# A change to a kernel

A Trainium2 kernel in raw Bass. Each change is traced through the code before it is run; then its result is given, and at the end why.

## The inputs

From the reference program:

~~~python
D_MODEL = 1024
BATCH = 1
SEQ = 512
DEPTH = 1
HEAD_DIM = 64
MOBA_HEADS = D_MODEL // (2 * HEAD_DIM)
DIFF_HEADS = D_MODEL // (4 * HEAD_DIM)
MOBA_WIDTH = MOBA_HEADS * HEAD_DIM
DIFF_QK_WIDTH = DIFF_HEADS * 2 * HEAD_DIM
DIFF_V_DIM = 2 * HEAD_DIM
DIFF_WIDTH = DIFF_HEADS * DIFF_V_DIM
MIX_WIDTH = MOBA_WIDTH + DIFF_WIDTH
IN_PROJ_WIDTH = 3 * MOBA_WIDTH + 2 * DIFF_QK_WIDTH + DIFF_WIDTH
MOBA_BLOCK = 256
MOBA_TOPK = 3
MOBA_QCHUNK = 32
DENSE_QBLOCK = 128
FFN_HIDDEN = ((8 * D_MODEL + 3 * 256 - 1) // (3 * 256)) * 256
ROPE_THETA = 10000.0
RMS_EPS = 1e-6
kernel_name = "hymba_moba_diffattn_swiglu"
_drawn_inputs = setup_inputs
def setup_inputs(seed: int = 0) -> dict:
    key = jax.random.key(seed)
    ks = jax.random.split(key, 17)
    f32 = jnp.float32
    def nrm(k, shape, scale):
        return jax.random.normal(k, shape, f32) * scale
    def gain(k, shape):
        return 1.0 + 0.02 * jax.random.normal(k, shape, f32)
    L = DEPTH
    return {
        "x": jax.random.normal(ks[0], (BATCH, SEQ, D_MODEL), f32),
        "attn_norm": gain(ks[1], (L, D_MODEL)),
        "w_in": nrm(ks[2], (L, D_MODEL, IN_PROJ_WIDTH), D_MODEL ** -0.5),
        "moba_q_norm": gain(ks[3], (L, HEAD_DIM)),
        "moba_k_norm": gain(ks[4], (L, HEAD_DIM)),
        "diff_q_norm": gain(ks[5], (L, HEAD_DIM)),
        "diff_k_norm": gain(ks[6], (L, HEAD_DIM)),
        "lambda_q1": nrm(ks[7], (L, HEAD_DIM), 0.1),
        "lambda_k1": nrm(ks[8], (L, HEAD_DIM), 0.1),
        "lambda_q2": nrm(ks[9], (L, HEAD_DIM), 0.1),
        "lambda_k2": nrm(ks[10], (L, HEAD_DIM), 0.1),
        "diff_subln": gain(ks[11], (L, DIFF_V_DIM)),
        "w_out": nrm(ks[12], (L, MIX_WIDTH, D_MODEL), MIX_WIDTH ** -0.5),
        "ffn_norm": gain(ks[13], (L, D_MODEL)),
        "w_gate": nrm(ks[14], (L, D_MODEL, FFN_HIDDEN), D_MODEL ** -0.5),
        "w_up": nrm(ks[15], (L, D_MODEL, FFN_HIDDEN), D_MODEL ** -0.5),
        "w_down": nrm(ks[16], (L, FFN_HIDDEN, D_MODEL), FFN_HIDDEN ** -0.5),
    }
def setup_inputs(seed=0):
    import zlib
    import numpy as np
    out = dict(_drawn_inputs(seed))
    spreads = {}
    factors = {'attn_norm': 2.757,
     'moba_q_norm': 8.0,
     'moba_k_norm': 8.0,
     'diff_q_norm': 4.857,
     'diff_k_norm': 4.754,
     'lambda_k1': 2.926,
     'lambda_q2': 7.528,
     'lambda_k2': 8.0,
     'diff_subln': 4.741,
     'ffn_norm': 4.152}
    for name, (base, spread) in spreads.items():
        noise = np.random.default_rng([zlib.crc32(name.encode()), seed]).standard_normal(out[name].shape)
        drawn = base * np.exp(spread * noise) if base else spread * noise
        out[name] = __import__('jax').numpy.asarray(drawn.astype(out[name].dtype))
    for name, factor in factors.items():
        out[name] = (out[name] * factor).astype(out[name].dtype)
    return out
~~~

## The kernel

This version passes the check below. Parts that the changes do not touch are left out, as marked.

~~~python
from contextlib import ExitStack
import concourse.bass as bass
from concourse import mybir
ALU = mybir.AluOpType
ACT = mybir.ActivationFunctionType
AX = mybir.AxisListType
F32 = mybir.dt.float32
F32R = mybir.dt.float32r
U32 = mybir.dt.uint32
P = 128
SEQ = 512
D = 1024
# ... lines 13 to 16 left out
TT = SEQ // P
# ... lines 18 to 23 left out
RSQRT_OPS = 9
# ... lines 25 to 30 left out
VISITS = ((0, 1), (2,), (3,))
NV = len(VISITS)
FIRST_HALF, SECOND_HALF = slice(0, D // 2), slice(D // 2, D)
# ... lines 34 to 41 left out
HALF = SEQ // 2
KTH = KT // 2
SLOTS = 4
# ... lines 45 to 57 left out
PLACE = {q: n for n, q in enumerate(ORDER)}
PRODUCTS = len(ORDER)
AGAIN = SLOTS
FIRST = ((4, 0, 0), (4, 1, 1), (5, 0, 2), (5, 1, 3), (2, 0, 0), (2, 1, 1), (3, 0, 2), (3, 1, 3))
SUM_ORDER = [(u, n) for u in range(1, UNITS) for n in (1, 2, 3, 4)]
SUM_AT = {s: n + 1 for n, s in enumerate(SUM_ORDER)}
def done(n):
    return n + AGAIN + 1
DOWN = ("P1", "P2", "P5", "P6", "P3", "P7", "P4")
CHUNKS = (UNITS + 1) // 2
STEPS = len(DOWN) * CHUNKS
HOMES = {("B11", c): c for c in range(CHUNKS)} | {("B21", c): 6 + c for c in range(CHUNKS)} | {
    ("B22", c): (12, 13, 6, 7, 8, 9)[c] for c in range(CHUNKS)}
SUM_HALF = UNITS // 2 + 1
def step_at(q, c):
    return DOWN.index(q) * CHUNKS + c
def chunk_pairs(c):
    return min(2, UNITS - 2 * c)
def tenant(home, role):
    return 1 + (role == "B22" and home in (6, 7, 8, 9))
def build(nc, x, wt, vec, gain2, lams, ident_in, mask_in, cos_in, sin_in, out):
    with ExitStack() as ctx:
        cursor = [16512]
        def place(name, shape, dt, at=None):
            n = 4
            for s in shape[1:]:
                n *= s
            if at is None:
                at = cursor[0]
                cursor[0] += n
            return nc.alloc_sbuf_tensor_at(name, shape, dt, offset=at), at
        def sem(name):
            return ctx.enter_context(nc.semaphore(name))
        X, _ = place("residual", [P, TT, D], F32)
        RAW, _ = place("w_raw", [P, 4, D], F32)
# ... lines 93 to 99 left out
        QG, at_tmp = place("q_gained", [P, SEQ], F32)
        QR, _ = place("q_rotated", [P, SEQ], F32)
        QS, _ = place("q_roped", [P, SEQ], F32)
        KG, _ = place("k_gained", [P, SEQ], F32)
        KR, _ = place("k_rotated", [P, SEQ], F32)
        KS, _ = place("k_roped", [P, SEQ], F32)
        VT, _ = place("v_by_dim", [P, SEQ], F32)
# ... lines 107 to 112 left out
        WO, _ = place("w_out_parts", [P, 2, D], F32R, at_tmp)
        KB = 1024
# ... lines 115 to 117 left out
        SC, _ = place("h2_sum_parts", [P, 5, 2, KTH, HALF], F32R, r0 + SHIFT)
        LATE = [place(f"down_raw_{n}", [P, D], F32, r0 + (4 * n if n < 5 else 34) * KB)[0] for n in range(6)]
        SN, _ = place("hidden_sums", [P, UNITS, HALF], F32, r0 + 22 * KB)
# ... lines 121 to 124 left out
        HID, _ = place("hidden", [P, FT, SEQ], F32, r0 + 62 * KB + SHIFT)
        A1, _ = place("h2_first_parts", [P, 2, KT, HALF], F32R, r0 + 106 * KB + SHIFT)
        AR, _ = place("hidden_parts", [P, SLOTS, 2, SEQ], F32R, r0 + 106 * KB + 512)
# ... lines 128 to 130 left out
        VF, _ = place("v_turned", [P, TT, P], F32, r2)
        QF, _ = place("q_ready", [P, SEQ], F32, r2 + 8 * KB)
        KF, _ = place("k_ready", [P, SEQ], F32, r2 + 10 * KB)
        SQQ, _ = place("q_squared", [P, SEQ], F32, r2 + 16 * KB)
        SQK, _ = place("k_squared", [P, SEQ], F32, r2 + 18 * KB)
        MSR, _ = place("mean_square_rows", [P, 2, HALF], F32, r2 + 2 * KB)
        KBC, _ = place("k_rstd_spread", [P, TT, 2, HEAD], F32, r2 + 20 * KB)
        ON, _ = place("o_normed", [P, TT, P], F32, r2 + 22 * KB)
# ... lines 139 to 144 left out
        SR, _ = place("h2_sums", [P, 4, KTH, HALF], F32, r2 + 2 * KB + SHIFT)
        PT, _ = place("probsT", [P, 2, TT, SEQ], F32, r3)
        JUNK, _ = place("squares", [P, 2, D], F32, r3 + 16 * KB)
# ... lines 148 to 170 left out
        ps = ctx.enter_context(nc.psum_tensor("ps", [P, 8, SEQ], F32))
# ... lines 172 to 216 left out
        q_ev = sem("q_evacuated")
        k_ev = sem("k_evacuated")
        v_ev = sem("v_evacuated")
        q_rot = sem("q_rotated_in")
        k_rot = sem("k_rotated_in")
        q_step = sem("q_rope_step")
# ... lines 223 to 258 left out
        y_done = sem("down_rows")
        y_add = sem("output_added")
        stored = sem("stored")
# ... lines 262 to 298 left out
        def hidden_block(rows, tokens, first, count):
            f = 2 * first + rows
            qs = slice(tokens * HALF, (tokens + 1) * HALF)
            return HID[:, f:f + 2 * count - 1:2, qs]
# ... lines 303 to 308 left out
        def hidden_part(s, part):
            m = chunk_pairs(s % CHUNKS)
            return AR[:, s % SLOTS, part, 0:m * HALF].rearrange("p (f q) -> p f q", q=HALF)
# ... lines 312 to 320 left out
        def bank(q, u):
# ... lines 322 to 326 left out
        def _(sp):
            def load(g, slot, back):
                if back:
                    sp.wait_ge(w_lo, g - (back - 1))
                sp.dma_start(RAW[:, slot], wt[g]).then_inc(raw_in[slot], 16)
            def rotate(dst, src, evac, pool, done, p):
                sp.wait_ge(evac, p * 2 + 2)
                if from_(p, 1):
                    sp.wait_ge(pool, p * 3)
                for b in range(4):
                    sp.dma_start(dst[32 * b:32 * b + 32], src[32 * (b ^ 1):32 * (b ^ 1) + 32]).then_inc(done, 16)
            def load_half(j):
                sp.dma_start(RAW[:, j, FIRST_HALF], wt[j, :, FIRST_HALF]).then_inc(half_in[j], 16)
            def load_rest(j):
                sp.dma_start(RAW[:, j, SECOND_HALF], wt[j, :, SECOND_HALF]).then_inc(raw_in[j], 16)
            for t in range(TT):
                sp.dma_start(X[:, t], x[t]).then_inc(x_in[t], 16)
# ... lines 344 to 348 left out
            sp.dma_start(cosT[:], cos_in).then_inc(rope_in, 16)
            sp.dma_start(sinT[:], sin_in).then_inc(rope_in, 16)
            sp.dma_start(mask[:], mask_in).then_inc(misc_in, 16)
            sp.dma_start(LAM0[:], lams).then_inc(misc_in, 16)
            def pair_loads(p):
                load(p * 3 + 3, 0, 3)
                rotate(QR, QG, q_ev, q_step, q_rot, p)
# ... lines 356 to 359 left out
            with sp.Fori(1, PAIRS) as p:
# ... lines 361 to 364 left out
            def unit_load(u, role):
                n = ROLES.index(role)
                if u == 0:
                    sp.wait_ge(w_lo, G_FFN - 3 + n)
                elif u == 1:
                    sp.wait_ge(wo_s, 2 * TT)
                else:
                    last = {"B11": "Q1", "B21": "Q4", "B12": "Q7", "B22": "Q3"}[role] if u > 2 else role
                    sp.wait_ge(c_lo, PLACE[last, u - 2] + 1)
                    if role == "B11" and u > 2:
                        sp.wait_ge(sums_w, SUM_AT[u - 2, 1])
                g = G_FFN + 4 * u + (role in ("B12", "B22"))
                k = (role in ("B21", "B22")) * KTH * P
                sp.dma_start(unit_raw(u, role).rearrange("p (f n) -> p f n", f=2),
                             wt[g:g + 3:2, :, k:k + KTH * P].rearrange("f p n -> p f n")).then_inc(
                                 (raw_in, raw1_in)[u % 2][n], 16)
            def down_load(role, c):
                home = HOMES[role, c]
                if tenant(home, role) == 2:
                    sp.wait_ge(c_lo, PRODUCTS + step_at("P2", home - 6) + 1)
                elif home < 8:
                    u = UNITS - 2 + home // 4
                    last = ("Q1", "Q4", "Q7", "Q3")[home % 4]
                    sp.wait_ge(c_lo, PLACE[last, u] + 1)
                    if home % 4 == 0:
                        sp.wait_ge(sums_w, SUM_AT[u, 1])
                else:
                    sp.wait_ge(c_used, done(PRODUCTS - 1))
                sp.dma_start(down_raw(role, c).rearrange("p (f n) -> p f n", n=SEQ),
                             down_rows(role, c)).then_inc(down_raw_sem(role, c), 16)
            for u in range(UNITS):
                for role in ROLES:
                    unit_load(u, role)
                if u == 0:
                    sp.wait_ge(o_turn, PAIRS - MOBA_PAIRS)
                    sp.dma_start(G2[:], gain2).then_inc(gain2_in, 16)
            for role in ("B11", "B21", "B22"):
                for c in range(CHUNKS):
                    down_load(role, c)
            for n, (tt, half, added) in enumerate(((0, 0, 1), (1, 0, 1), (0, 1, 2), (1, 1, 2), (2, 1, 3), (3, 1, 3),
                                                   (2, 0, 4), (3, 0, 5))):
                sp.wait_ge(y_add, added)
                sp.dma_start(out[tt, :, half * SEQ:(half + 1) * SEQ],
                             X[:, tt, half * SEQ:(half + 1) * SEQ]).then_inc(stored, 16)
            sp.wait_ge(stored, 16 * 2 * TT)
        @block.gpsimd
        def _(pool):
            def add_to_sums(q, role, c):
                pool.wait_ge(c_lo, PRODUCTS + step_at(q, c) + 1)
                pool.dma_start(down_raw("B11", c).rearrange("p (f n) -> p f n", n=SEQ), down_rows(role, c),
                               accum_op=ALU.add).then_inc(tb_added[c], 16)
            for c in range(CHUNKS):
                add_to_sums("P1", "B12", c)
            for c in range(CHUNKS):
                add_to_sums("P5", "B22", c)
            for c in range(CHUNKS):
                add_to_sums("P6", "B21", c)
            for c in range(CHUNKS):
                pool.wait_ge(c_lo, PRODUCTS + step_at("P3", c) + 1)
                pool.dma_start(down_raw("B22", c).rearrange("p (f n) -> p f n", n=SEQ), down_rows("B12", c),
                               accum_op=ALU.add).then_inc(t3_added[c], 16)
        @block.scalar
        def _(act):
# ... lines 428 to 434 left out
            def out_hi(g):
                if g == RING3:
                    act.wait_ge(raw_in[3], 16)
                    act.wait_ge(q_step, 3 * PAIRS)
# ... lines 439 to 446 left out
            def product_hi(n):
                if n < SLOTS:
                    act.wait_ge(ring_used, 1)
                else:
                    act.wait_ge(c_used, done(n - SLOTS))
# ... lines 452 to 458 left out
                nc.scalar.activation(WH[:, n % SLOTS], product_source(n), ACT.Copy).then_inc(c_hi, 1)
            def evacuate(p, j, bank, SQ, G, ev, col, evs, o_used):
# ... lines 461 to 465 left out
                nc.scalar.activation(SQ[:], ps[:, bank], ACT.Square).then_inc(ev, 1)
                if from_(p, 1):
                    act.wait_ge(evs, p * 3)
                nc.scalar.activation(G[:], ps[:, bank], ACT.Copy, scale=VEC[:, bass.ds(p + col, 1)]).then_inc(ev, 1)
            def q_evac(p, o_used):
                evacuate(p, 0, 0, SQQ, QG, q_ev, Q_GAIN, q_step, o_used)
# ... lines 472 to 478 left out
            def mean_square_copy(p):
# ... lines 480 to 482 left out
                nc.scalar.activation(MSR[0:MS_ROWS], ps[0:MS_ROWS, 6:8, 0:HALF],
                                     ACT.Copy).then_inc(msr_ev, 1)
            def exps(t, v, moba):
                act.wait_ge(nb_s, t * NV + (v + 1))
                for qt in VISITS[v]:
                    W = (qt + 1) * P
                    at = score_at(qt)
                    for a in range(2):
# ... lines 491 to 496 left out
                        nc.scalar.activation(PR[qt % 2][:, a, 0:W], ps[:, 2 + a, at:at + W], ACT.Exp,
                                             bias=NB[:, i:i + 1], scale=RQ[:, i:i + 1],
                                             accum_out=SUM[:, i:i + 1]).then_inc(ex_s, 1)
            def pt_copy(t, qt, moba):
                for a in maps(moba):
# ... lines 502 to 504 left out
                    bank, at = 4 + (a if moba else qt % 2), turned_at(qt, moba)
                    nc.scalar.activation(PT[:, a, 0:qt + 1, qt * P:(qt + 1) * P],
                                         ps[:, bank, at:at + (qt + 1) * P].rearrange("p (k q) -> p k q", q=P),
                                         ACT.Copy).then_inc(pt_ev, 1)
            def o_squares(t):
                act.wait_ge(pv_s, t + 1)
                act.wait_ge(ms_s, min(t + 2, PAIRS) if isinstance(t, int) else t + 2)
                for qt in range(TT):
                    qs = slice(qt * P, (qt + 1) * P)
                    ins = nc.scalar.activation(SQQ[:, qs], ps[:, 6, qs], ACT.Square, accum_out=SO[:, qt:qt + 1])
# ... lines 515 to 522 left out
            def x_squares(t, before):
# ... lines 524 to 526 left out
                nc.scalar.activation(JUNK[:, 0], X[:, t], ACT.Square, accum_out=SS[:, t:t + 1]).then_inc(x_sq, 1)
# ... lines 528 to 532 left out
            def early_hi(j, half):
                act.wait_ge(half_in[j] if half == FIRST_HALF else raw_in[j], 16)
                ins = nc.scalar.activation(WH[:, j, half], RAW[:, j, half], ACT.Copy)
                ins.then_inc(half_hi if half == FIRST_HALF else w_hi, 1)
# ... lines 537 to 633 left out
            for n in range(SLOTS):
# ... lines 635 to 640 left out
            def first_hi(tt):
                act.wait_ge(h2r_s, tt + 1)
                qs = slice(tt * P, (tt + 1) * P)
                nc.scalar.activation(A1[:, 0, :, qs], H2R[:, :, qs], ACT.Copy).then_inc(a1_hi, 1)
            def second_hi(tt):
                act.wait_ge(h2r_s, tt + 1)
                qs, qr = slice((tt - 2) * P, (tt - 1) * P), slice(tt * P, (tt + 1) * P)
                nc.scalar.activation(SC[:, 3:5, 0, :, qs], H2R[:, :, qr].rearrange("p (b k) q -> p b k q", b=2),
# ... lines 649 to 652 left out
            def keep_q1(u):
# ... lines 654 to 656 left out
                nc.scalar.activation(C1[:], ps[:, bank("Q1", u)], ACT.Copy).then_inc(c1_s, 1)
            def keep_q16(u):
# ... lines 659 to 661 left out
                nc.scalar.activation(V2[u % 2][:], ps[:, bank("Q6", u)], ACT.Copy).then_inc(v2_s, 1)
            def keep_q167(u):
# ... lines 664 to 666 left out
                nc.scalar.activation(V3[:], ps[:, bank("Q7", u)], ACT.Copy).then_inc(v3_s, 1)
# ... lines 668 to 673 left out
            def silu_second(u):
                act.wait_ge(c_used, done(PLACE["Q4", u]))
                act.wait_ge(hid_s, 2 * u if u == 1 else 2 * u - 1)
                nc.scalar.activation(G1[:], ps[:, bank("Q4", u)], ACT.Silu).then_inc(sg1_s, 1)
            def down_hi(s):
                n, q, c = PRODUCTS + s, DOWN[s // CHUNKS], s % CHUNKS
                act.wait_ge(c_used, done(n - SLOTS))
# ... lines 681 to 686 left out
                nc.scalar.activation(WH[:, n % SLOTS, 0:chunk_pairs(c) * SEQ], down_source(q, c),
                                     ACT.Copy).then_inc(c_hi, 1)
            def hidden_hi(s):
                q, c = DOWN[s // CHUNKS], s % CHUNKS
                part = 1 if 2 * c + chunk_pairs(c) <= SUM_HALF else 2
                if s < SLOTS:
                    act.wait_ge(c_used, done(PLACE["Q2", UNITS - 1]))
                else:
                    act.wait_ge(c_used, done(PRODUCTS + s - SLOTS))
# ... lines 696 to 706 left out
            for tt in range(TT):
# ... lines 708 to 710 left out
                nc.scalar.activation(JUNK2[:], X[:, tt], ACT.Square, accum_out=S2[:, tt:tt + 1]).then_inc(s2_s, 1)
# ... lines 712 to 729 left out
            for n, (q, u) in enumerate(ORDER):
# ... lines 731 to 744 left out
                if n + SLOTS < PRODUCTS:
                    product_hi(n + SLOTS)
                else:
                    down_hi(n + SLOTS - PRODUCTS)
                    hidden_hi(n + SLOTS - PRODUCTS)
            for s in range(SLOTS, STEPS):
# ... lines 751 to 753 left out
        def _(dve):
# ... lines 755 to 757 left out
            def rsqrt(src, n, scale, chain, turn, eps=None):
                a, y, z = (v[:, 0:n] for v in (NA, NY, NZ))
                at = turn * RSQRT_OPS
                if eps is None:
                    step(nc.vector.tensor_scalar(a, src, scale, EPS, ALU.mult, ALU.add), chain, at + 1)
                else:
                    step(nc.vector.scalar_tensor_tensor(out=a, in0=src, scalar=scale, in1=eps, op0=ALU.mult,
                                                        op1=ALU.add), chain, at + 1)
                step(nc.vector.tensor_scalar(y.bitcast(U32), a.bitcast(U32), -0.5, float(RSQRT_MAGIC),
                                             ALU.mult, ALU.add), chain, at + 2)
                step(nc.vector.tensor_tensor(z, y, y, ALU.mult), chain, at + 3)
                step(nc.vector.scalar_tensor_tensor(out=z, in0=z, scalar=-0.5 * CUBIC, in1=a, op0=ALU.mult,
                                                    op1=ALU.mult), chain, at + 4)
                step(nc.vector.scalar_tensor_tensor(out=y, in0=z, scalar=1.5 * CUBIC, in1=y, op0=ALU.add,
                                                    op1=ALU.mult), chain, at + 5)
                step(nc.vector.scalar_tensor_tensor(out=z, in0=y, scalar=1.0 / CUBIC ** 2, in1=y, op0=ALU.mult,
                                                    op1=ALU.mult), chain, at + 6)
                step(nc.vector.tensor_tensor(z, z, a, ALU.mult), chain, at + 7)
                step(nc.vector.scalar_tensor_tensor(out=z, in0=z, scalar=-10.0 / 3.0, in1=z, op0=ALU.add,
                                                    op1=ALU.mult), chain, at + 8)
                step(nc.vector.scalar_tensor_tensor(out=y, in0=z, scalar=5.0, in1=y, op0=ALU.add, op1=ALU.mult),
                     chain, at + 9)
# ... lines 780 to 794 left out
            def product_lo(n):
                dve.wait_ge(c_hi, n + 1)
                nc.vector.tensor_tensor(WL[:, n % SLOTS], product_source(n), WH[:, n % SLOTS].bitcast(F32),
                                        ALU.subtract).then_inc(c_lo, 1)
            def scales(p):
# ... lines 800 to 806 left out
                for half in range(2):
                    spread = y[:, :, 1, half].rearrange("p (a j) -> p j a", a=2)
                    nc.vector.tensor_copy(KBC[:, 2 * half:2 * half + 2],
# ... lines 810 to 815 left out
            def rope_cos(p, G, S, ev, step):
                dve.wait_ge(ev, p * 2 + 2)
                nc.vector.tensor_tensor(S[:], G[:], cosT[:], ALU.mult).then_inc(step, 1)
            def rope_sin(p, R, S, ready, rot, step):
                dve.wait_ge(rot, p * 64 + 64)
                nc.vector.tensor_tensor(R[:], R[:], sinT[:], ALU.mult).then_inc(step, 1)
                dve.wait_ge(step, p * 3 + 2)
                nc.vector.tensor_tensor(ready[:], S[:], R[:], ALU.add).then_inc(step, 1)
            def q_rope(p):
                if from_(p, 1):
                    dve.wait_ge(sc_s, p * NV)
                rope_cos(p, QG, QS, q_ev, q_step)
                rope_sin(p, QR, QS, QF, q_rot, q_step)
            def k_rope_cos(p):
                rope_cos(p, KG, KS, k_ev, k_step)
            def k_rope_sin(p):
                rope_sin(p, KR, KS, KS, k_rot, k_step)
# ... lines 833 to 846 left out
            def maxima(t, v):
                n = t * NV + (v + 1)
                first, blocks = VISITS[v][0], len(VISITS[v])
                i = slice(2 * first, 2 * (first + blocks))
                at = P if v == 0 else first * P
                diagonal = ps[:, 2:4, at:at + blocks * P].rearrange("p a (b k) -> p a b k", b=blocks)
                dve.wait_ge(sc_s, n)
                nc.vector.tensor_tensor(diagonal, diagonal,
                                        mask[:].unsqueeze(1).unsqueeze(1).broadcast_to([P, 2, blocks, P]),
                                        ALU.add).then_inc(masked, 1)
                dve.wait_ge(masked, n)
                for qt in VISITS[v]:
                    s0 = score_at(qt)
                    ins = nc.vector.tensor_reduce(MX[:, 2 * qt:2 * qt + 2], ps[:, 2:4, s0:s0 + (qt + 1) * P], AX.X,
# ... lines 861 to 866 left out
            def norm(t, v, moba):
                first, blocks = VISITS[v][0], len(VISITS[v])
                i, last = 2 * first, 2 * (first + blocks)
                dve.wait_ge(ex_s, t * 8 + last)
                nc.vector.reciprocal(RS[:, i:last], SUM[:, i:last]).then_inc(rs_s, 1)
                dve.wait_ge(rs_s, t * NV + (v + 1))
                if not moba:
                    nc.vector.scalar_tensor_tensor(out=NL[:, first:first + blocks], in0=SUM[:, i:last:2], scalar=MLAM,
                                                   in1=RS[:, i + 1:last:2], op0=ALU.mult,
                                                   op1=ALU.mult).then_inc(lr_s, 1)
                    dve.wait_ge(lr_s, t * NV + (v + 1 - NV * MOBA_PAIRS))
                for qt in VISITS[v]:
# ... lines 879 to 884 left out
                    else:
                        nc.vector.scalar_tensor_tensor(out=p0, in0=p1, scalar=NL[:, qt:qt + 1], in1=p0, op0=ALU.mult,
                                                       op1=ALU.add).then_inc(pn_s, 1)
# ... lines 888 to 906 left out
            nc.vector.memset(QS[:, 0:P], 0.0).then_inc(zero_s, 1)
            dve.wait_ge(x_in[2], 16)
            nc.vector.scalar_tensor_tensor(out=JUNK[:, 1], in0=X[:, 2], scalar=1.0, in1=X[:, 2], op0=ALU.mult,
                                           op1=ALU.mult, accum_out=SS[:, 2:3]).then_inc(x_sq_dve, 1)
            dve.wait_ge(small_in, 16)
            def early_lo(j, half):
                if half == FIRST_HALF:
# ... lines 914 to 916 left out
                ins = nc.vector.tensor_tensor(WL[:, j, half], RAW[:, j, half], WH[:, j, half].bitcast(F32),
                                              ALU.subtract)
                ins.then_inc(half_lo if half == FIRST_HALF else w_lo, 1)
# ... lines 920 to 934 left out
            for half in range(2):
                nc.vector.tensor_scalar(EX.rearrange("p (a j s f) -> p f a j s", a=2, j=2, s=2)[:, half],
                                        NA[:, 2 * half:2 * half + 2].unsqueeze(1).unsqueeze(3).broadcast_to([P, 2, 2, 2]),
                                        EPS, None, ALU.mult).then_inc(ex_ready, 1)
            nc.vector.tensor_copy(XR, y).then_inc(xr_s, 1)
            dve.wait_ge(misc_in, 32)
            for j in range(2):
                step(nc.vector.tensor_tensor(LAM0[:, 2 * j * HEAD:(2 * j + 1) * HEAD],
                                             LAM0[:, 2 * j * HEAD:(2 * j + 1) * HEAD],
                                             LAM0[:, (2 * j + 1) * HEAD:(2 * j + 2) * HEAD], ALU.mult),
                     lam_step, j + 1)
                nc.vector.tensor_reduce(LP[:, j:j + 1], LAM0[:, 2 * j * HEAD:(2 * j + 1) * HEAD], AX.X,
                                        ALU.add).then_inc(lam_dot, 1)
            nc.vector.tensor_scalar(SUBG, VEC[:, 24:25], 1.0 - LAMBDA_INIT, None, ALU.mult)
            dve.wait_ge(lam_exp, 1)
            step(nc.vector.tensor_tensor(MLAM, LP[:, 3:4], LP[:, 2:3], ALU.subtract), lam_step, 3)
            nc.vector.tensor_scalar(MLAM, MLAM, -LAMBDA_INIT, None, ALU.add).then_inc(lam_s, 1)
            project_lo(0, 3)
            dve.wait_ge(rope_in, 32)
            q_rope(0)
            scales(0)
            k_rope_cos(0)
            k_rope_sin(0)
            k_norm(0)
            project_lo(0, 4)
            dve.wait_ge(lam_s, 1)
            maxima(0, 0)
            project_lo(1, 2)
            v_scale(0)
            norm(0, 0, True)
            maxima(0, 1)
            norm(0, 1, True)
            maxima(0, 2)
            project_lo(1, 3)
            norm(0, 2, True)
            q_rope(1)
            k_rope_cos(1)
# ... lines 972 to 976 left out
            with dve.Fori(1, MOBA_PAIRS) as t:
# ... lines 978 to 986 left out
                q_rope(t + 1)
                k_rope_cos(t + 1)
# ... lines 989 to 1002 left out
            q_rope(5)
            k_rope_cos(5)
# ... lines 1005 to 1008 left out
            with dve.Fori(MOBA_PAIRS + 1, PAIRS - 1) as t:
# ... lines 1010 to 1020 left out
                q_rope(t + 1)
                k_rope_cos(t + 1)
# ... lines 1023 to 1043 left out
            def add_residual(half, tt):
                dve.wait_ge(wo_s, TT * half + tt + 1)
                at = (slice(None), tt, slice(half * SEQ, (half + 1) * SEQ))
                nc.vector.tensor_tensor(X[at], ps[:, OUT_BANKS[half][tt]], X[at], ALU.add).then_inc(res, 1)
            def first_lo(tt):
                dve.wait_ge(a1_hi, tt + 1)
                qs = slice(tt * P, (tt + 1) * P)
                nc.vector.tensor_tensor(A1[:, 1, :, qs], H2R[:, :, qs], A1[:, 0, :, qs].bitcast(F32),
                                        ALU.subtract).then_inc(a1_lo, 1)
            def second_lo(tt):
                dve.wait_ge(a2_hi, tt - 1)
                qs, qr = slice((tt - 2) * P, (tt - 1) * P), slice(tt * P, (tt + 1) * P)
                nc.vector.tensor_tensor(SC[:, 3:5, 1, :, qs], H2R[:, :, qr].rearrange("p (b k) q -> p b k q", b=2),
                                        SC[:, 3:5, 0, :, qs].bitcast(F32), ALU.subtract).then_inc(a2_lo, 1)
            def sums(tt):
                dve.wait_ge(h2r_s, tt + 1)
                first, second = slice((tt - 2) * P, (tt - 1) * P), slice(tt * P, (tt + 1) * P)
                nc.vector.tensor_tensor(SR[:, 0, :, first], H2R[:, 0:KTH, second], H2R[:, KTH:KT, second],
                                        ALU.subtract).then_inc(sa_s, 1)
                dve.wait_ge(sa_s, tt - 1)
                nc.vector.tensor_tensor(SR[:, 1, :, first], SR[:, 0, :, first], H2R[:, 0:KTH, first],
                                        ALU.subtract).then_inc(ss2_s, 1)
            def sum_2():
                nc.vector.tensor_tensor(SR[:, 2], H2R[:, 0:KTH, 0:HALF], H2R[:, 0:KTH, HALF:SEQ],
                                        ALU.subtract).then_inc(ss3_s, 1)
            def sum_3():
                dve.wait_ge(ss2_s, 2)
                nc.vector.tensor_tensor(SR[:, 3], H2R[:, KTH:KT, 0:HALF], SR[:, 1], ALU.add).then_inc(ss4_s, 1)
            def w_sum(u, n):
                b11, b21, b12, b22 = (unit_raw(u, role) for role in ROLES)
                if n == 1:
# ... lines 1075 to 1078 left out
                    nc.vector.tensor_tensor(T1[:], b11, b12, ALU.add).then_inc(sums_w, 1)
                if n == 2:
# ... lines 1081 to 1084 left out
                    nc.vector.tensor_tensor(T2[:], T1[:], b22, ALU.add).then_inc(sums_w, 1)
                if n == 3:
                    dve.wait_ge(sums_w, SUM_AT[u, 2])
                    nc.vector.tensor_tensor(b12, b22, b12, ALU.add).then_inc(sums_w, 1)
                if n == 4:
# ... lines 1090 to 1092 left out
                    nc.vector.tensor_tensor(b21, T2[:], b21, ALU.add).then_inc(sums_w, 1)
# ... lines 1094 to 1096 left out
            def gate_first(u):
# ... lines 1098 to 1100 left out
                nc.vector.tensor_tensor(G0[:], ps[:, bank("Q2", u)], C1[:], ALU.add).then_inc(g0_s, 1)
            def up_second(u):
# ... lines 1103 to 1106 left out
                nc.vector.tensor_tensor(U1[:], ps[:, bank("Q5", u)], V3[:], ALU.subtract).then_inc(u1_s, 1)
            def hidden_second(u):
                dve.wait_ge(sg1_s, u + 1)
                dve.wait_ge(u1_s, u)
                nc.vector.tensor_tensor(HID[:, 2 * u:2 * u + 2, HALF:SEQ], G1[:].rearrange("p (f q) -> p f q", f=2),
                                        U1[:].rearrange("p (f q) -> p f q", f=2), ALU.mult).then_inc(hid_s, 1)
            def up_and_hidden_first(u):
                dve.wait_ge(v2_s, u)
                dve.wait_ge(c_used, done(PLACE["Q3", u]))
                nc.vector.tensor_tensor(U0[:], ps[:, bank("Q3", u)], V2[u % 2][:], ALU.subtract).then_inc(u0_s, 1)
                dve.wait_ge(sg0_s, u + 1)
                dve.wait_ge(u0_s, u)
                nc.vector.tensor_tensor(HID[:, 2 * u:2 * u + 2, 0:HALF], G0[:].rearrange("p (f q) -> p f q", f=2),
                                        U0[:].rearrange("p (f q) -> p f q", f=2), ALU.mult).then_inc(hid_s, 1)
            def hidden_whole(n, G, sg, qs):
                dve.wait_ge(sg, 1)
                dve.wait_ge(c_used, n)
                nc.vector.tensor_tensor(HID[:, 0:2, qs], G[:].rearrange("p (f q) -> p f q", f=2),
                                        ps[:, FIRST[n - 1][0]].rearrange("p (f q) -> p f q", f=2),
                                        ALU.mult).then_inc(hid_s, 1)
            def down_lo(s):
                n, q, c = PRODUCTS + s, DOWN[s // CHUNKS], s % CHUNKS
                cs = slice(0, chunk_pairs(c) * SEQ)
                dve.wait_ge(c_hi, n + 1)
                nc.vector.tensor_tensor(WL[:, n % SLOTS, cs], down_source(q, c), WH[:, n % SLOTS, cs].bitcast(F32),
# ... lines 1132 to 1138 left out
            def hidden_sum_1(part):
                first, count = part_pairs(part)
                dve.wait_ge(c_used, done(PRODUCTS - 1))
                dve.wait_ge(hid_s, 2 * (first + count))
                nc.vector.tensor_tensor(SN[:, first:first + count], hidden_block(0, 1, first, count),
                                        hidden_block(1, 1, first, count), ALU.subtract).then_inc(s1_s, 1)
            def hidden_sum_3(part):
                first, count = part_pairs(part)
                dve.wait_ge(s1_s, part)
                nc.vector.tensor_tensor(hidden_block(0, 1, first, count), hidden_block(0, 0, first, count),
                                        hidden_block(0, 1, first, count), ALU.subtract).then_inc(s3_s, 1)
            def hidden_sum_2(part):
                first, count = part_pairs(part)
                dve.wait_ge(al_s, step_at("P5", (first + count - 1) // 2) + 1)
                nc.vector.tensor_tensor(SN[:, first:first + count], SN[:, first:first + count],
                                        hidden_block(0, 0, first, count), ALU.subtract).then_inc(s2_s_, 1)
            def hidden_sum_4(part):
                first, count = part_pairs(part)
                dve.wait_ge(al_s, step_at("P6", (first + count - 1) // 2) + 1)
                nc.vector.tensor_tensor(SN[:, first:first + count], SN[:, first:first + count],
                                        hidden_block(1, 0, first, count), ALU.add).then_inc(s4_s, 1)
            def fold(q, tokens, half, banks, op, added):
                dve.wait_ge(c_used, done(PRODUCTS + step_at(q, CHUNKS - 1)))
                at = (slice(None), slice(2 * tokens, 2 * tokens + 2), slice(half * SEQ, (half + 1) * SEQ))
                if op == ALU.add:
                    nc.vector.tensor_tensor(X[at], X[at], ps[:, banks:banks + 2], ALU.add).then_inc(added, 1)
                else:
                    nc.vector.tensor_tensor(X[at], X[at], ps[:, banks:banks + 2], ALU.subtract).then_inc(added, 1)
# ... lines 1167 to 1173 left out
            for tt in range(TT):
# ... lines 1175 to 1181 left out
                nc.vector.scalar_tensor_tensor(out=HN2[:, tt], in0=X[:, tt], scalar=y, in1=G2[:], op0=ALU.mult,
# ... lines 1183 to 1192 left out
            hidden_whole(4, G0, sg0_s, slice(0, HALF))
# ... lines 1194 to 1201 left out
            hidden_whole(8, G1, sg1_s, slice(HALF, SEQ))
            for n, (q, u) in enumerate(ORDER):
# ... lines 1204 to 1215 left out
                if n + SLOTS < PRODUCTS:
                    product_lo(n + SLOTS)
                else:
                    down_lo(n + SLOTS - PRODUCTS)
                    hidden_lo(n + SLOTS - PRODUCTS)
# ... lines 1221 to 1226 left out
            for s in range(SLOTS, STEPS):
# ... lines 1228 to 1231 left out
                if s == step_at("P2", 3):
                    fold("P1", 0, 0, 0, ALU.add, x11a_s)
# ... lines 1234 to 1241 left out
                if s == step_at("P5", 3):
                    dve.wait_ge(x11a_s, 1)
                    fold("P2", 0, 0, 2, ALU.add, y_add)
# ... lines 1245 to 1248 left out
                if s == step_at("P6", 3):
                    fold("P5", 1, 1, 4, ALU.add, x22a_s)
                if s == step_at("P6", 5):
                    hidden_sum_4(2)
                if s == step_at("P3", 3):
                    fold("P6", 0, 1, 0, ALU.subtract, x12a_s)
                if s == step_at("P7", 3):
                    dve.wait_ge(x12a_s, 1)
                    fold("P3", 0, 1, 4, ALU.add, y_add)
                if s == step_at("P4", 3):
                    dve.wait_ge(x22a_s, 1)
                    fold("P7", 1, 1, 0, ALU.subtract, y_add)
                    fold("P7", 1, 0, 0, ALU.add, x21a_s)
            dve.wait_ge(x21a_s, 1)
            for t in range(2):
                dve.wait_ge(y_done, t + 1)
                at = (slice(None), 2 + t, slice(0, SEQ))
                nc.vector.tensor_tensor(X[at], ps[:, 6 + t], X[at], ALU.add).then_inc(y_add, 1)
        @block.tensor
        def _(pe):
            def product(dst, lh, ll, rh, rl, start, stop):
                nc.tensor.matmul(dst, lh, rh, start=start, stop=False, skip_group_check=True)
                nc.tensor.matmul(dst, lh, rl, start=False, stop=False, skip_group_check=True)
                return nc.tensor.matmul(dst, ll, rh, start=False, stop=stop, skip_group_check=True)
            def project(p, n):
                j, k = divmod(n, KT)
                early = not from_(p, 1) and j < 2
                if early and k == 0:
                    pe.wait_ge(half_hi, j + 1)
                    pe.wait_ge(half_lo, j + 1)
                if k == (KTH if early else 0):
                    pe.wait_ge(w_hi, p * 3 + (j + 1))
                    pe.wait_ge(w_lo, p * 3 + (j + 1))
                if k == 0:
# ... lines 1283 to 1286 left out
                    if j == 2:
                        pe.wait_ge(q_ev, p * 2 + 2)
# ... lines 1289 to 1291 left out
                w = slice(k * P, (k + 1) * P)
                ins = product(ps[:, j % 2], WH[:, j, w], WL[:, j, w], H1[:, k, 0], H1[:, k, 1], k == 0, k == KT - 1)
# ... lines 1294 to 1301 left out
            def mean_square_rows(p):
                for half in range(2):
                    for n, SQ in enumerate((SQQ, SQK)):
                        at = 32 * (2 * n + half)
                        for a in range(2):
                            rows = slice(a * HEAD, (a + 1) * HEAD)
                            ins = nc.tensor.matmul(ps[at:at + 1, 6 + a, 0:HALF], IND[rows, a:a + 1],
                                                   SQ[rows, half * HALF:(half + 1) * HALF], start=True, stop=True,
# ... lines 1310 to 1330 left out
            def scores(t, v):
                first = VISITS[v][0]
                if v == 0:
                    pe.wait_ge(q_step, t * 3 + 3)
                    pe.wait_ge(kn_s, t + 1)
                if from_(t, 1) or v >= 1:
                    pe.wait_ge(ex_s, t * 8 + 2 * first)
                rows = (slice(0, HEAD), slice(HEAD, P))
                for qt in VISITS[v]:
                    W = (qt + 1) * P
                    at = score_at(qt)
                    for a in range(2):
                        ins = nc.tensor.matmul(ps[:, 2 + a, at:at + W], QF[rows[a], qt * P:W], KF[rows[a], 0:W],
                                               start=True, stop=True, skip_group_check=True)
                ins.then_inc(sc_s, 1)
            def turn_p(t, qt, moba, squares_of=None):
                for a in maps(moba):
# ... lines 1348 to 1354 left out
                    bank, at = 4 + (a if moba else qt % 2), turned_at(qt, moba)
                    for kt in range(qt + 1):
                        if squares_of is not None and (a, kt) == (maps(moba)[-1], qt):
                            squares_ready(squares_of)
                        ins = nc.tensor.transpose(ps[:, bank, at + kt * P:at + (kt + 1) * P],
                                                  PR[qt % 2][:, a, kt * P:(kt + 1) * P], ident[:])
                    ins.then_inc(pt_s, 1)
            def heads_out(t, part, moba):
# ... lines 1363 to 1367 left out
                if moba:
                    for kt in (2 * part, 2 * part + 1):
                        qs = slice(kt * P, SEQ)
                        for a in range(2):
                            rows = slice(a * HEAD, (a + 1) * HEAD)
                            ins = nc.tensor.matmul(ps[rows, 6, qs], VF[:, kt, rows], PT[:, a, kt, qs], start=kt == 0,
                                                   stop=kt == TT - 1, skip_group_check=True)
                else:
                    for qt in ((0, 1, 2), (3,))[part]:
                        qs = slice(qt * P, (qt + 1) * P)
                        for kt in range(qt + 1):
                            ins = nc.tensor.matmul(ps[:, 6, qs], PT[:, 0, kt, qs], VF[:, kt], start=kt == 0,
# ... lines 1380 to 1387 left out
            def w_out(half, tt, k):
                cs = slice((k % 2) * SEQ, (k % 2 + 1) * SEQ)
                g = G_OUT + KT // 2 * half + k // 2
                if half == 1:
                    wh, wl = H1[:, k, 0], H1[:, k, 1]
                elif g < RING3:
                    wh, wl = WH[:, k // 2, cs], WL[:, k // 2, cs]
                else:
                    wh, wl = WO[:, 0, cs], WO[:, 1, cs]
                pe.wait_ge(w_lo, g + 1)
                pe.wait_ge(ml_s, k + 1)
                qs = slice(tt * P, (tt + 1) * P)
                ins = product(ps[:, OUT_BANKS[half][tt]], MIX[:, k, 0, qs], MIX[:, k, 1, qs], wh, wl, k == 0, k == KT - 1)
                if (half, tt, k) == (0, TT - 1, KT - 3):
# ... lines 1402 to 1404 left out
            def idle(n, bank, at):
                for _ in range(n):
                    nc.tensor.matmul(ps[:, bank, at:at + P], QS[:, 0:P], QS[:, 0:P], start=True, stop=True)
# ... lines 1408 to 1410 left out
            for tt in range(TT):
                pe.wait_ge(x_in[tt], 16)
                for k in range(KT):
                    if (tt, k) == (TT - 1, KT - 1):
                        idle(IDLE, k, tt * P)
                    ins = nc.tensor.transpose(ps[:, k, tt * P:(tt + 1) * P], X[:, tt, k * P:(k + 1) * P], ident[:])
                    if tt == TT - 1:
                        ins.then_inc(x_turned, 1)
            def first_pass(k, weights, part, start):
                w = slice(k * P, (k + 1) * P)
# ... lines 1421 to 1568 left out
            for tt in range(TT):
                w_out(0, tt, 7)
            def turn_h2(tt):
                pe.wait_ge(hn, tt + 1)
                if tt == 0:
                    pe.wait_ge(res, TT)
                else:
                    pe.wait_ge(h2r_s, tt)
                for k in range(KT):
                    ins = nc.tensor.transpose(ps[:, k // 4, (k % 4) * P:(k % 4 + 1) * P], HN2[:, tt, k * P:(k + 1) * P],
                                              ident[:])
                ins.then_inc(h2_turned, 1)
            for tt in range(TT):
                for k in range(6 if tt == 0 else 0, KT):
                    w_out(1, tt, k)
                    if (tt, k) == (2, 1):
                        turn_h2(0)
                    if (tt, k) == (3, 0):
                        turn_h2(1)
            def first_product(i):
                bank, half, slot = FIRST[i]
                if i < 4:
                    pe.wait_ge(a1_lo, 2)
                else:
                    pe.wait_ge(a2_lo, 2)
                pe.wait_ge(c_lo, slot + 1)
                pe.wait_ge(res, {4: TT + 1, 5: TT + 2, 2: TT, 3: 2 * TT}[bank])
                for f in range(2):
                    if (i, f) == (0, 1):
                        turn_h2(2)
                    if (i, f) == (2, 1):
                        turn_h2(3)
                    for k in range(KTH):
                        w = slice((f * KTH + k) * P, (f * KTH + k + 1) * P)
                        if i < 4:
                            rh, rl = A1[:, 0, KTH * half + k], A1[:, 1, KTH * half + k]
                        else:
                            rh, rl = SC[:, 3 + half, 0, k], SC[:, 3 + half, 1, k]
                        ins = product(ps[:, bank, f * HALF:(f + 1) * HALF], WH[:, slot, w], WL[:, slot, w], rh, rl,
                                      half == 0 and f == 0 and k == 0, k == KTH - 1)
                ins.then_inc(c_used, 1)
            def gate_product(n):
# ... lines 1611 to 1633 left out
                pe.wait_ge(c_lo, n + 1)
                for f in range(2):
                    for k in range(KTH):
                        w = slice((f * KTH + k) * P, (f * KTH + k + 1) * P)
                        if q in ("Q1", "Q2"):
                            kk = k + KTH * (q == "Q2")
                            rh, rl = A1[:, 0, kk], A1[:, 1, kk]
                        else:
                            i = ("Q6", "Q5", "Q7", "Q3", "Q4").index(q)
                            rh, rl = SC[:, i, 0, k], SC[:, i, 1, k]
                        ins = product(ps[:, bank(q, u), f * HALF:(f + 1) * HALF], WH[:, n % SLOTS, w],
                                      WL[:, n % SLOTS, w], rh, rl,
                                      q in ("Q1", "Q2", "Q5") and f == 0 and k == 0, k == KTH - 1)
                ins.then_inc(c_used, 1)
            def down(s, pair, t):
                q, c = DOWN[s // CHUNKS], s % CHUNKS
                n = (PRODUCTS + s) % SLOTS
                bank = {"P1": 0, "P6": 0, "P7": 0, "P2": 2, "P5": 4, "P3": 4, "P4": 6}[q]
                qs, cs = slice(pair * HALF + t * P, pair * HALF + (t + 1) * P), slice(pair * SEQ, (pair + 1) * SEQ)
                begin = q in ("P1", "P2", "P5", "P4") and c == 0 and pair == 0
                return product(ps[:, bank + t], AR[:, s % SLOTS, 0, qs], AR[:, s % SLOTS, 1, qs],
                               WH[:, n, cs], WL[:, n, cs], begin, c == CHUNKS - 1 and pair == chunk_pairs(c) - 1)
            def down_ready(s):
                pe.wait_ge(c_lo, PRODUCTS + s + 1)
                pe.wait_ge(al_s, s + 1)
            for i in range(len(FIRST)):
                first_product(i)
            for n in range(SLOTS, PRODUCTS):
                gate_product(n)
            TAIL = 2
            for s in range(STEPS - TAIL):
                down_ready(s)
                if s == step_at("P5", 0):
                    pe.wait_ge(sg1_s, UNITS)
                    pe.wait_ge(u0_s, UNITS - 1)
                if s == step_at("P6", 0):
                    pe.wait_ge(x11a_s, 1)
                if s == step_at("P3", 0):
                    pe.wait_ge(x22a_s, 1)
                if s == step_at("P7", 0):
                    pe.wait_ge(x12a_s, 1)
                for pair in range(chunk_pairs(s % CHUNKS)):
                    for t in range(2):
                        ins = down(s, pair, t)
                ins.then_inc(c_used, 1)
            for s in range(STEPS - TAIL, STEPS):
                down_ready(s)
            for t in range(2):
                for s in range(STEPS - TAIL, STEPS):
                    for pair in range(chunk_pairs(s % CHUNKS)):
                        ins = down(s, pair, t)
                ins.then_inc(y_done, 1)
def kernel(**inputs):
    import numpy as _np
    import concourse.bacc as _bacc
    from concourse import mybir as _mybir
    from concourse.bass_utils import run_bass_kernel_spmd as _run
    a = {k: _np.ascontiguousarray(v) for k, v in inputs.items()}
    f32 = _np.float32
    def columns(w, c):
        return w[:, c:c + P].reshape(KT, P, P).transpose(1, 0, 2).reshape(P, D)
    w_in = a["w_in"][0]
    tiles = []
    for p in range(PAIRS):
        base, n = (0, p) if p < MOBA_PAIRS else (3 * MOBA_PAIRS * P, p - MOBA_PAIRS)
        for j in range(3):
# ... lines 1700 to 1738 left out
~~~

## The check

Each version is built for the chip and then run in the instruction-level simulator with its race detector on. The run must end, and the outputs must be finite and agree with the reference within bounds. A version can fail by a data race, a semaphore race, a deadlock, NaN or inf, wrong values, a read of memory that it has not written, or a refusal by the build. The simulator fills memory that was never written with NaN and refuses most reads of bytes that still belong to an earlier tile.

## Change 1, to the kernel above

~~~diff
--- before.py
+++ after.py
@@ -69,6 +69,7 @@
 HOMES = {("B11", c): c for c in range(CHUNKS)} | {("B21", c): 6 + c for c in range(CHUNKS)} | {
     ("B22", c): (12, 13, 6, 7, 8, 9)[c] for c in range(CHUNKS)}
 SUM_HALF = UNITS // 2 + 1
+LAST = (slice(0, HALF), slice(HALF, SEQ))
 def step_at(q, c):
     return DOWN.index(q) * CHUNKS + c
 def chunk_pairs(c):
@@ -401,12 +402,12 @@
             for role in ("B11", "B21", "B22"):
                 for c in range(CHUNKS):
                     down_load(role, c)
-            for n, (tt, half, added) in enumerate(((0, 0, 1), (1, 0, 1), (0, 1, 2), (1, 1, 2), (2, 1, 3), (3, 1, 3),
-                                                   (2, 0, 4), (3, 0, 5))):
+            first, second = slice(0, SEQ), slice(SEQ, 2 * SEQ)
+            for tt, cs, added in ((0, first, 1), (1, first, 1), (0, second, 2), (1, second, 2), (2, second, 3),
+                                  (3, second, 3), (2, first, 4), (3, LAST[0], 5), (3, LAST[1], 6)):
                 sp.wait_ge(y_add, added)
-                sp.dma_start(out[tt, :, half * SEQ:(half + 1) * SEQ],
-                             X[:, tt, half * SEQ:(half + 1) * SEQ]).then_inc(stored, 16)
-            sp.wait_ge(stored, 16 * 2 * TT)
+                sp.dma_start(out[tt, :, cs], X[:, tt, cs]).then_inc(stored, 16)
+            sp.wait_ge(stored, 16 * (2 * TT + 1))
         @block.gpsimd
         def _(pool):
             def add_to_sums(q, role, c):
@@ -1260,10 +1261,10 @@
                     fold("P7", 1, 1, 0, ALU.subtract, y_add)
                     fold("P7", 1, 0, 0, ALU.add, x21a_s)
             dve.wait_ge(x21a_s, 1)
-            for t in range(2):
-                dve.wait_ge(y_done, t + 1)
-                at = (slice(None), 2 + t, slice(0, SEQ))
-                nc.vector.tensor_tensor(X[at], ps[:, 6 + t], X[at], ALU.add).then_inc(y_add, 1)
+            for n, (t, cs) in enumerate(((0, slice(0, SEQ)), (1, LAST[0]), (1, LAST[1]))):
+                dve.wait_ge(y_done, n + 1)
+                at = (slice(None), 2 + t, cs)
+                nc.vector.tensor_tensor(X[at], ps[:, 6 + t, cs], X[at], ALU.add).then_inc(y_add, 1)
         @block.tensor
         def _(pe):
             def product(dst, lh, ll, rh, rl, start, stop):
@@ -1645,13 +1646,13 @@
                                       WL[:, n % SLOTS, w], rh, rl,
                                       q in ("Q1", "Q2", "Q5") and f == 0 and k == 0, k == KTH - 1)
                 ins.then_inc(c_used, 1)
-            def down(s, pair, t):
+            def down(s, pair, t, first=0, last=SEQ):
                 q, c = DOWN[s // CHUNKS], s % CHUNKS
                 n = (PRODUCTS + s) % SLOTS
                 bank = {"P1": 0, "P6": 0, "P7": 0, "P2": 2, "P5": 4, "P3": 4, "P4": 6}[q]
-                qs, cs = slice(pair * HALF + t * P, pair * HALF + (t + 1) * P), slice(pair * SEQ, (pair + 1) * SEQ)
+                qs, cs = slice(pair * HALF + t * P, pair * HALF + (t + 1) * P), slice(pair * SEQ + first, pair * SEQ + last)
                 begin = q in ("P1", "P2", "P5", "P4") and c == 0 and pair == 0
-                return product(ps[:, bank + t], AR[:, s % SLOTS, 0, qs], AR[:, s % SLOTS, 1, qs],
+                return product(ps[:, bank + t, first:last], AR[:, s % SLOTS, 0, qs], AR[:, s % SLOTS, 1, qs],
                                WH[:, n, cs], WL[:, n, cs], begin, c == CHUNKS - 1 and pair == chunk_pairs(c) - 1)
             def down_ready(s):
                 pe.wait_ge(c_lo, PRODUCTS + s + 1)
@@ -1678,10 +1679,10 @@
                 ins.then_inc(c_used, 1)
             for s in range(STEPS - TAIL, STEPS):
                 down_ready(s)
-            for t in range(2):
+            for t, cs in ((0, slice(0, SEQ)), (1, LAST[0]), (1, LAST[1])):
                 for s in range(STEPS - TAIL, STEPS):
                     for pair in range(chunk_pairs(s % CHUNKS)):
-                        ins = down(s, pair, t)
+                        ins = down(s, pair, t, cs.start, cs.stop)
                 ins.then_inc(y_done, 1)
 def kernel(**inputs):
     import numpy as _np
~~~

### Trace

1. The diff, hunk by hunk.
 - A module constant `LAST` holds two column slices, 0:256 and 256:512 (HALF = 512 // 2).
 - SP stores: eight DMAs become nine. Tile 3's first half is cut into `LAST[0]` (y_add 5) and `LAST[1]` (y_add 6). The final wait on `stored` becomes 16 * 9.
 - DVE tail: two adds become three: bank 6 whole, bank 7 columns 0:256, bank 7 columns 256:512. They wait for y_done 1, 2, 3.
 - `down` takes `first`/`last`, which narrow the PSUM destination and the WH/WL columns.
 - PE tail: two passes become three, each incrementing `y_done`.

2. Constants. FFN_HIDDEN = (8192 + 767) // 768 * 256 = 11 * 256 = 2816. The visible arithmetic fits UNITS = 11 pairs: HOMES gives `B11` six chunks, so CHUNKS = 6 and STEPS = 7 * 6 = 42. TAIL = 2, so the tail steps are s = 40 and 41, which are P4 with c = 4 and 5. `chunk_pairs(4)` = 2 and `chunk_pairs(5)` = min(2, 1) = 1. Each tail pass therefore has three `down` calls, or nine matmuls.

3. Do the default arguments keep the earlier calls intact? For s < 40, `down(s, pair, t)` gives `ps[:, bank + t, 0:512]` and `cs = slice(pair * SEQ, pair * SEQ + SEQ)`, the same as before. In the tail, pass 2 uses cols 0:256 of bank 7 with weights pair*512 to pair*512+256. Pass 3 uses 256:512 of bank 7 with weights pair*512+256 to pair*512+512. Destination and moving widths are both 256, and the pair-1 end is 1024, inside WH's row as the old slices were. Shapes and column correspondence hold.

4. Does a half-width pass damage the accumulation bits? `begin` needs c == 0, and the tail has c = 4 and 5, so `start` is False in every tail matmul. Bank 7 was started at s = 36, pair 0, t = 1, over all 512 columns, and steps 36 to 39 accumulated on it. By the Trainium skill's page "PSUM — Partial Sum Buffer", a write without the first flag adds where the bit is set, per column. Nothing clears bank 7 between the passes. `stop` is True at the last product of each half and carries no effect on the data, and `skip_group_check=True` is passed. The sums are right: each column receives each of the three tail products once.

5. Are the weights and parts still resident for the third pass? `down_ready(40)` and `down_ready(41)` come before all passes. The slots are 40 % 4 and 41 % 4 for AR, and the matching WH/WL slots. No step 44 or 45 exists to overwrite them, since the producing loops end at STEPS = 42.

6. `y_add` count. The P2 fold gives 1, P3 gives 2, P7 subtract gives 3. The tail adds give 4 (tile 2, first), 5 (tile 3, 0:256), 6 (tile 3, 256:512). SP's list asks 1, 1, 2, 2, 3, 3, 4, 5, 6. All increments are by DVE in order. Nine DMAs give `stored` = 144 = 16 * (2 * 4 + 1). The only waiter wants the complete total, so no partial completion can satisfy it early.

7. Can the store of `LAST[0]` race the following add? SP's DMA reads X[:, 3, 0:256] after y_add 5. DVE's last add reads and writes X[:, 3, 256:512]. The bytes are disjoint in SBUF, and the store of the second piece waits for 6. The earlier P7 add into X[:, 2:4, 0:512] is covered by `dve.wait_ge(x21a_s, 1)`. The out slices cover tile 3 columns 0:256, 256:512 and 512:1024 exactly.

8. Operands of the new adds: one PSUM input `ps[:, 7, cs]`, one SBUF input, SBUF output, all fp32 and [128, 256]. The VectorE rule of at most one PSUM tensor input is kept. `first, second` in the SP body are plain locals, assigned before the loop that uses them.

9. Now PE against DVE on PSUM at the tail, which is where banks matter. PE order: pass 1 writes bank 6, y_done 1; pass 2 writes bank 7, columns 0:256, y_done 2; pass 3 writes bank 7, columns 256:512, y_done 3. DVE order: wait 1, read bank 6; wait 2, read `ps[:, 7, 0:256]`; wait 3, read `ps[:, 7, 256:512]`. Before the change DVE's read of bank 6 overlapped PE writes to bank 7 only, and bank 7 was read after PE had finished.

10. Does anything hold pass 3 until the second add has read? The PE loop is `for t, cs in (...)`, with `down` calls and `ins.then_inc(y_done, 1)` only. It has no wait on `y_add` or any DVE semaphore. Does anything hold the second DVE add until pass 3 ends? Its line is `dve.wait_ge(y_done, n + 1)` with n = 1, so 2 is enough, and that value exists when pass 2's last matmul completes, with nine more matmuls to follow in the same bank.

11. Do they overlap in time, or only on paper? Pass 2 is nine matmuls of 256 columns, about 256/2.4 ≈ 107 ns each, some 960 ns. In that time DVE's bank 6 add of 512 fp32 elements, (512+151)/0.96 ≈ 691 ns, is finished or nearly so. DVE then begins the 256-element read of bank 7 right when PE starts pass 3, which lasts about another 960 ns. Overlap is the expected schedule.

12. Do disjoint columns save it? The PSUM page states that a TensorE write and a VectorE read on one bank and quadrant collide even at disjoint columns of the bank, that the hardware does not arbitrate, and that guarding must be by bank × quadrant. Both accesses here cover all 128 partitions, so all four quadrants meet. The columns 0:256 and 256:512 share the 2 KiB bank 7. The step 9 pair is therefore an unordered conflict. By bytes alone there would be none, so the finding rests on the checker tracking banks, which the listed failure kinds include.

13. Other PE/DVE pairs near the tail: fold("P7") reads banks 0 and 1 while PE is on banks 6 and 7, with no sharing. Deadlock: PE waits nothing new, DVE's wait for 3 is met by the third pass, SP's wait for 6 by DVE. No cycle.

14. Weighing. Values, counts and shapes close. The one fault is the second tail add reading bank 7 while PE writes its other half, with neither engine waiting on the other. The forecast is a PSUM bank conflict, reported as a data race. The remaining doubt is whether the detector compares banks or only bytes.

Verdict before the run: it fails with a data race (chance of passing: 14 in 100).

### Result

The version failed with a data race.

~~~text
PsumBankConflict: PSUM bank conflict (core 0): DVE READ(ps) and the earlier PE WRITE(ps) both use PSUM bank 7, partitions 0-31, and nothing orders them: the earlier instruction is PE instruction #3618 and engine DVE is only synchronized with PE instructions through #3609.
Prior Instruction I-7088 :  PE Matmult out=[dt.float32@ps_set+3840:[[4096, 128], [1, 256]]] in=[dt.float32r@w_hi_51_set+3328:[[4096, 128], [1, 256]], dt.float32r@hidden_parts_88_set+1664:[[4096, 128], [1, 128]]] start_tensor_calc=False stop_tensor_calc=True tile_size=(128, 128) tile_position=(0, 0)  update:S[down_rows]++1
Current Instruction I-3161 : DVE TensorTensor wait:S[down_rows]>=2 out=[dt.float32@residual_49_set+3072:[[4096, 128], [1, 256]]] in=[dt.float32@ps_set+3584:[[4096, 128], [1, 256]], dt.float32@residual_49_set+3072:[[4096, 128], [1, 256]]] op=AluOpType.add  update:S[output_added]++1
~~~

## Trying a fix

Steps 9 to 12 already found this fault: PE instruction #3618, the last matmul of pass 3, writes bank 7 columns 256:512, while the second add, waiting `down_rows` >= 2, reads columns 0:256 and is synchronized only through #3609. Pass 3 needs its own bank; bank 3 is free after P2's fold.

~~~diff
--- before.py
+++ after.py
@@ -1262,8 +1262,9 @@
                     fold("P7", 1, 0, 0, ALU.add, x21a_s)
             dve.wait_ge(x21a_s, 1)
-            for n, (t, cs) in enumerate(((0, slice(0, SEQ)), (1, LAST[0]), (1, LAST[1]))):
+            for n, (t, bank_at, cs) in enumerate(((0, 6, slice(0, SEQ)), (1, 7, slice(0, SEQ)), (1, 3, LAST[1]))):
                 dve.wait_ge(y_done, n + 1)
+                dve.wait_ge(y_add, n + 3)
                 at = (slice(None), 2 + t, cs)
-                nc.vector.tensor_tensor(X[at], ps[:, 6 + t, cs], X[at], ALU.add).then_inc(y_add, 1)
+                nc.vector.tensor_tensor(X[at], ps[:, bank_at, cs], X[at], ALU.add).then_inc(y_add, 1)
         @block.tensor
         def _(pe):
@@ -1653,6 +1654,8 @@
                 qs, cs = slice(pair * HALF + t * P, pair * HALF + (t + 1) * P), slice(pair * SEQ + first, pair * SEQ + last)
                 begin = q in ("P1", "P2", "P5", "P4") and c == 0 and pair == 0
-                return product(ps[:, bank + t, first:last], AR[:, s % SLOTS, 0, qs], AR[:, s % SLOTS, 1, qs],
-                               WH[:, n, cs], WL[:, n, cs], begin, c == CHUNKS - 1 and pair == chunk_pairs(c) - 1)
+                begin = begin or (first > 0 and s == STEPS - TAIL and pair == 0)
+                end = (c == CHUNKS - 1 or s == STEPS - TAIL - 1) and pair == chunk_pairs(c) - 1
+                return product(ps[:, 3 if first > 0 else bank + t, first:last], AR[:, s % SLOTS, 0, qs],
+                               AR[:, s % SLOTS, 1, qs], WH[:, n, cs], WL[:, n, cs], begin, end)
             def down_ready(s):
                 pe.wait_ge(c_lo, PRODUCTS + s + 1)
@@ -1680,4 +1683,5 @@
             for s in range(STEPS - TAIL, STEPS):
                 down_ready(s)
+            pe.wait_ge(y_add, 1)
             for t, cs in ((0, slice(0, SEQ)), (1, LAST[0]), (1, LAST[1])):
                 for s in range(STEPS - TAIL, STEPS):
~~~

Pass 3 starts a fresh sum in bank 3, held behind P2's fold by `y_add` 1. The second add takes all of bank 7, including the sums of steps 36 to 39; the third waits for `y_add` 5 and adds bank 3. SP's totals stay the same. The risks are reading bank 7's upper half between accumulations, which the extra stop at step 39 marks, and a left-out user of bank 3; both seem small. Chance of passing: 86 in 100.

The patched version passed the check.

The pass confirms that a separate bank for pass 3 cures the conflict, with the patched version not run on a chip. Given up: the second add covers all of bank 7, so the `LAST[0]` store also waits for columns 256:512. The `y_add` waits for 3 and 4 add order nothing needs; no run tested the extra stop alone. Bank 3 being free rests partly on left-out lines. Pass 3 does not strictly need its own bank: with change 1's adds kept, PE could instead wait for `y_add` 5 before pass 3 in bank 7, an order that no run tried.

## Why change 1 failed

The deciding rule is in the Trainium skill's "PSUM — Partial Sum Buffer": two engines must be ordered per bank × quadrant, not per byte. Before the change each tail bank had one PE pass and one read, and bank 7 was read after its last matmul.

A chip would be harmed where the accesses overlap: the page reports `PSUM_COLLISION`, status 1004 and mostly wrong read data. This kernel was not run on a chip.

The trace in hindsight. The forecast was right. Step 12 decided it, on the ground laid by steps 9 and 10. Step 10's "nine more matmuls to follow in the same bank" agrees with the message. The result settles step 14's doubt "whether the detector compares banks or only bytes": it compares banks.

One clause is false: step 12 says that the listed failure kinds include the tracking of banks, but the check names a data race and says nothing of banks, so step 14's doubt was open until the run. Step 2's UNITS = 11 was inferred, since its defining line is left out. Step 11's "about 256/2.4 ≈ 107 ns each" is a guess for these float32r operands; the finding does not need it, because nothing orders the pair. Step 5 rests partly on loop bodies that are left out.

The patched version keeps three passes and three adds, and sums the last piece of steps 40 and 41 in a bank of its own.

To carry over. When an accumulation's last pass is split by columns so that a reader can start early, check whether both pieces lie in one 2 KiB PSUM bank and the same quadrants; if so, the VectorE or ScalarE read of the first must be ordered against every TensorE write of the second, or the second piece needs another bank.
